# A change to a kernel

A Trainium2 kernel in Tile. Each change is traced through the code before it is run; then its result is given, and at the end why.

## The inputs

From the reference program:

~~~python
D_MODEL = 1024
BATCH = 1
SEQ = 1024
DEPTH = 1
N_META = 16
GRID_W = 64
EPS = 1e-6
MLA_HEADS = 8
MLA_NOPE = 128
MLA_ROPE = 64
MLA_V = 128
MLA_Q_RANK = 256
MLA_KV_RANK = 256
MLA_WIDTH = MLA_HEADS * MLA_V
ROPE_BASE = 10000.0
Q_BLOCK = 128
NA_HEADS = 16
NA_HEAD_DIM = 64
NA_WIDTH = NA_HEADS * NA_HEAD_DIM
NA_WIN_R = 8
NA_WIN_C = 16
D_INNER = MLA_WIDTH + NA_WIDTH
IN_SIZES = (MLA_Q_RANK, MLA_KV_RANK, MLA_ROPE, MLA_WIDTH, NA_WIDTH, NA_WIDTH, NA_WIDTH, NA_WIDTH)
D_IN_PROJ = sum(IN_SIZES)
kernel_name = "hybrid_mla_neighbourhood_attention_encoder_layer"
_drawn_inputs = setup_inputs
def setup_inputs(seed: int = 0) -> dict:
    key = jax.random.key(seed)
    ks = jax.random.split(key, 20)
    f32 = jnp.float32
    def nrm(k, shape, scale):
        return jax.random.normal(k, shape, f32) * scale
    def gain(k, shape):
        return 1.0 + 0.05 * jax.random.normal(k, shape, f32)
    return {
        "x": jax.random.normal(ks[0], (BATCH, SEQ, D_MODEL), f32),
        "meta_tokens": nrm(ks[1], (N_META, D_MODEL), 1.0),
        "norm_w": gain(ks[2], (DEPTH, D_MODEL)),
        "w_in": nrm(ks[3], (DEPTH, D_MODEL, D_IN_PROJ), D_MODEL ** -0.5),
        "q_lat_norm_w": gain(ks[4], (DEPTH, MLA_Q_RANK)),
        "kv_lat_norm_w": gain(ks[5], (DEPTH, MLA_KV_RANK)),
        "w_uq": nrm(ks[6], (DEPTH, MLA_Q_RANK, MLA_HEADS * (MLA_NOPE + MLA_ROPE)), MLA_Q_RANK ** -0.5),
        "w_ukv": nrm(ks[7], (DEPTH, MLA_KV_RANK, MLA_HEADS * (MLA_NOPE + MLA_V)), MLA_KV_RANK ** -0.5),
        "mla_qn_w": gain(ks[8], (DEPTH, MLA_NOPE)),
        "mla_qpe_w": gain(ks[9], (DEPTH, MLA_ROPE)),
        "mla_kn_w": gain(ks[10], (DEPTH, MLA_NOPE)),
        "mla_kpe_w": gain(ks[11], (DEPTH, MLA_ROPE)),
        "na_q_norm_w": gain(ks[12], (DEPTH, NA_HEAD_DIM)),
        "na_k_norm_w": gain(ks[13], (DEPTH, NA_HEAD_DIM)),
        "na_rel_bias": nrm(ks[14], (DEPTH, NA_HEADS, 2 * NA_WIN_R - 1, 2 * NA_WIN_C - 1), 0.5),
        "na_meta_bias": nrm(ks[15], (DEPTH, NA_HEADS, N_META), 0.5),
        "w_out": nrm(ks[16], (DEPTH, D_INNER, D_MODEL), D_INNER ** -0.5),
    }
def setup_inputs(seed=0):
    import zlib
    import numpy as np
    out = dict(_drawn_inputs(seed))
    spreads = {}
    factors = {'norm_w': 7.907,
     'q_lat_norm_w': 8.0,
     'kv_lat_norm_w': 8.0,
     'mla_qn_w': 8.0,
     'mla_qpe_w': 8.0,
     'mla_kn_w': 8.0,
     'mla_kpe_w': 8.0,
     'na_q_norm_w': 8.0,
     'na_k_norm_w': 8.0,
     'na_meta_bias': 5.907}
    for name, (base, spread) in spreads.items():
        noise = np.random.default_rng([zlib.crc32(name.encode()), seed]).standard_normal(out[name].shape)
        drawn = base * np.exp(spread * noise) if base else spread * noise
        out[name] = jnp.asarray(drawn.astype(out[name].dtype))
    for name, factor in factors.items():
        out[name] = (out[name] * factor).astype(out[name].dtype)
    return out
~~~

## The kernel

This version passes the check below. Parts that the changes do not touch are left out, as marked.

~~~python
from contextlib import ExitStack
import numpy as np
import concourse.bass as bass
import concourse.tile as tile
from concourse import mybir
from concourse._compat import with_exitstack
from concourse.masks import make_identity
F32 = mybir.dt.float32
F32R = mybir.dt.float32r
AF = mybir.ActivationFunctionType
ALU = mybir.AluOpType
AX = mybir.AxisListType
PSUM = bass.MemoryType.PSUM
DRAM = bass.MemoryType.DRAM
P = 128
D = 1024
NC = D // P
NT = 8
NM = 16
H = 8
NPAIR = 8
ROWS, COLS = 16, 64
# ... lines 23 to 28 left out
WI = 400
WE = 272
KS = 144
L = 1040
# ... lines 33 to 38 left out
def hybrid_layer(ctx, tc, x, meta, norm_w, w_na, w_g, w_lat, lat_w, w_uq, w_ukv, vec128, qpe_w, kpe_w,
                 na_w, rel_bias, meta_bias, w_out, c_rope, c_ropem, c_sel, c_rowmask, c_imask, out):
    nc = tc.nc
    ctx.enter_context(tc.manual_schedule(engines={mybir.EngineType.PE}))
    V, S, G, T = nc.vector, nc.scalar, nc.gpsimd, nc.tensor
    const = ctx.enter_context(tc.tile_pool(name="const", bufs=1))
    dram = ctx.enter_context(tc.tile_pool(name="dram", bufs=1, space=DRAM))
# ... lines 46 to 53 left out
    def load_bc(ap, n, name, pool=const):
        t = pool.tile([P, n], F32, name=name)
        nc.sync.dma_start(t, bass.AP(tensor=ap.tensor, offset=ap.offset, ap=[[0, P], [1, n]]))
        return t
    base_d = dram.tile([16, P, NB * ROWS], F32, name="base_d")
    g_d = dram.tile([16, P, D], F32, name="g_d")
    y_d = dram.tile([16, P, D], F32, name="y_d")
    small = ctx.enter_context(tc.tile_pool(name="small", bufs=6))
    def rstd(ss, n, cnt, np_=P):
        v = small.tile([P, n], F32, name="rs_v", tag=f"rs_v{n}")[:np_]
        y = small.tile([P, n], F32, name="rs_y", tag=f"rs_y{n}")[:np_]
        t = small.tile([P, n], F32, name="rs_t", tag=f"rs_t{n}")[:np_]
        if isinstance(cnt, float):
            G.tensor_scalar(v, ss, cnt, EPS, op0=ALU.mult, op1=ALU.add)
        else:
            G.tensor_tensor(v, ss, cnt[:np_], op=ALU.mult)
            G.tensor_scalar(v, v, EPS, None, op0=ALU.add)
        G.tensor_tensor(y, v, mhalf[:np_, :n], op=ALU.pow)
        G.tensor_tensor(t, y, y, op=ALU.mult)
        G.tensor_tensor(t, t, v, op=ALU.mult)
        G.tensor_scalar(t, t, -0.5, 1.5, op0=ALU.mult, op1=ALU.add)
        G.tensor_tensor(y, y, t, op=ALU.mult)
        return y
    def lo_of(dst, src, hi, eng=V):
        eng.tensor_tensor(dst, src, f(hi), op=ALU.subtract)
    def mm(o, l, r, start, stop):
# ... lines 80 to 88 stand in the diff
    hTl = hp.tile([P, NC, D], F32R, name="hTl")
    hM = hp.tile([P, NC, NM], F32R, name="hM")
    hMl = hp.tile([P, NC, NM], F32R, name="hMl")
    def bank(tag):
        return psA.tile([P, 512], F32, name=f"ps_{tag}", tag=tag)
    def h_of(t, lo):
# ... lines 95 to 110 stand in the diff
    def proj(acc, t, w, s0, s1, c0=0, c1=NC):
        for c in range(c0, c1):
            for a, b in ((0, 0), (0, 1), (1, 0)):
                mm(acc, h_of(t, a)[:, c, :], w[b](c)[:, s0:s1],
                   c == 0 and a == 0 and b == 0, c == NC - 1 and a == 1)
    gctx = ExitStack()
    gp = gctx.enter_context(tc.tile_pool(name="gp", bufs=2))
# ... lines 118 to 129 stand in the diff
        r = rstd(ss, 1, 1.0 / D, n)
        h = sp.tile([P, D], F32, name="h", bufs=3)[:n]
        V.scalar_tensor_tensor(h, xt, r[:, 0:1], nwb[:n], op0=ALU.mult, op1=ALU.mult)
        hn[t] = h
    def h_tr(t):
        n = P if t < NT else NM
        h = hn.pop(t)
        for hf in range(2):
            ps = bank("tr" if hf else "o").rearrange("p (c q) -> p c q", c=4)[:, :, :n]
            for c in range(4):
                tr(ps[:, c, :], h[:, (hf * 4 + c) * P:(hf * 4 + c + 1) * P])
            cs = slice(hf * 4, hf * 4 + 4)
            dh = hT[:, cs, t * P:(t + 1) * P] if t < NT else hM[:, cs, :]
            dl = hTl[:, cs, t * P:(t + 1) * P] if t < NT else hMl[:, cs, :]
            S.copy(dh, ps)
            lo_of(dl, ps, dh)
    def gate(blk, w, s0, hf):
        acc = bank("acc" if hf else "s")
        ts_ = slice(hf * 512, hf * 512 + 512)
        for c in range(NC):
            mm(acc, w[0](c)[:, s0:s0 + P], hT[:, c, ts_], c == 0, False)
            mm(acc, w[0](c)[:, s0:s0 + P], hTl[:, c, ts_], False, False)
            mm(acc, w[1](c)[:, s0:s0 + P], hT[:, c, ts_], False, c == NC - 1)
        th = gp.tile([P, 512], F32, name="th")
        S.activation(th, acc, AF.Tanh, scale=0.5)
# ... lines 155 to 170 stand in the diff
    gate(1, gw, P, 0)
    h_tr(6)
    h_tr(7)
    gate(2, gw, 2 * P, 0)
    h_tr(NT)
    for b in range(3):
        gate(b, gw, b * P, 1)
    sel = load(c_sel, [120, ROWS, P], "sel", sp1)
    selr = sp1.tile([120, ROWS, P], F32R, name="selr")
    S.copy(selr, sel)
    rmask = load(c_rowmask, [P, ROWS], "rmask", sp1)
    rb = sp1.tile([120, 16, NB], F32, name="rb")
# ... lines 183 to 185 left out
    rbh = sp1.tile([120, 16, NB], F32R, name="rbh")
    rbl = sp1.tile([120, 16, NB], F32R, name="rbl")
    S.copy(rbh, rb)
    lo_of(rbl, rb, rbh)
    base = sp1.tile([P, 16, NB, ROWS], F32, name="base")
    def bias_rows(rk):
        ps = bank("tr" if rk % 2 else "o")[:, :384].rearrange("p (h b) -> p h b", h=16)
# ... lines 193 to 195 left out
    for gr in range(1, 6):
        gw = g_load(gr)
# ... lines 198 to 210 left out
    np1 = nx.enter_context(tc.tile_pool(name="na1", bufs=1, reuse_waits="tile"))
    np2 = nx.enter_context(tc.tile_pool(name="na2", bufs=2, reuse_waits="tile"))
# ... lines 213 to 217 left out
    PT = {}
    for j in range(2):
        for k in ("hi", "lo"):
            PT[j, k] = np1.tile([P, 4 * 384], F32R, name=f"PT{j}{k}")
    st = {}
    def na_load(p):
        d = st[p] = {}
        d["w"] = w_load(lambda k: w_na[p, :, 2 * k:2 * k + 2, :], 384)
    def na_bias(p):
# ... lines 227 to 231 left out
        b7 = np2.tile([P, 2, WE], F32, name="b7", bufs=1)
        mb = metab[:, 2 * p:2 * p + 2, :]
        im = imask[:, None, :].to_broadcast([P, 2, WI])
        G.tensor_copy(b0[:, :, 0:128], bs[:, :, 128:256])
        G.tensor_copy(b0[:, :, 128:144], mb)
        G.tensor_copy(b0[:, :, 144:272], bs[:, :, 256:384])
        for o, bb, w in ((0, 0, 128), (144, 8, 128), (288, 16, 112)):
            G.tensor_tensor(bi[:, :, o:o + w], bs[:, :, bb * 16:bb * 16 + w], im[:, :, o:o + w], op=ALU.add)
        G.memset(bi[:, :, 128:144], NEG)
        G.tensor_copy(bi[:, :, 272:288], mb)
        G.tensor_copy(b7[:, :, 0:128], bs[:, :, 0:128])
        G.tensor_copy(b7[:, :, 128:144], mb)
        G.tensor_copy(b7[:, :, 144:272], bs[:, :, 128:256])
        d["bi"], d["b0"], d["b7"] = bi, b0, b7
    def v_split(dst, src, n):
        s2 = src.rearrange("p (j d) -> p j d", j=2)
        S.copy(dst[:n, 0:4:3, :], s2)
        lo_of(dst[:n, 1:3, :], s2, dst[:n, 0:4:3, :])
    def na_nat(src, n, width):
# ... lines 251 to 257 stand in the diff
        r = rstd(ss, g, 1.0 / 64, n)
        r3 = raw.rearrange("p (g d) -> p g d", g=g)
        V.tensor_tensor(r3, r3, r[:, :, None].to_broadcast([n, g, 64]), op=ALU.mult)
        return raw
    def kslot(d, k, t0, t1, meta_):
        a = d[k].rearrange("p (t k) -> p t k", k=KS)[:, t0:t1]
        return a[:, :, :NM] if meta_ else a[:, :, NM:]
    def na_meta(p):
        d = st[p]
        d["kT"] = np2.tile([P, NT * KS], F32R, name="kT")
        d["kTl"] = np2.tile([P, NT * KS], F32R, name="kTl")
        d["V"], d["q"], d["ql"], d["nat"] = {}, {}, {}, {}
        acc = bank("acc")
        proj(acc[:NM, :256], NT, d["w"], 128, 384)
        Vm = np2.tile([NM, 4, 64], F32R, name="Vm")
        v_split(Vm, acc[:NM, 128:256], NM)
        d["Vm"] = Vm
        d["natm"] = na_nat(acc[:NM, :128], NM, 128)
    def na_meta_tr(p):
        d = st[p]
        ps = bank("tr")
        tr(ps[:, :NM], d["natm"])
        pb = ps[:, None, :NM].to_broadcast([P, NT, NM])
        S.copy(kslot(d, "kT", 0, NT, True), pb)
        lo_of(kslot(d, "kTl", 0, NT, True), pb, kslot(d, "kT", 0, NT, True))
# ... lines 283 to 289 stand in the diff
        d = st[p]
        nat = d["nat"].pop(t)
        ps = bank("tr")
        tr(ps[:, :P], nat[:, :P])
        tr(ps[:, P:2 * P], nat[:, P:])
        qh = np2.tile([P, P], F32R, name="qh", bufs=4)
        ql = np2.tile([P, P], F32R, name="ql", bufs=4)
        kh, kl = kslot(d, "kT", t, t + 1, False)[:, 0], kslot(d, "kTl", t, t + 1, False)[:, 0]
        S.copy(kh, ps[:, P:2 * P])
        lo_of(kl, ps[:, P:2 * P], kh)
        S.activation(qh, ps[:, :P], AF.Copy, scale=qkwn)
        V.scalar_tensor_tensor(ql, ps[:, :P], qkwn, f(qh), op0=ALU.mult, op1=ALU.subtract)
        d["q"][t], d["ql"][t] = qh, ql
    def na_vp(p, t):
        d = st[p]
        vp = np2.tile([P, 4, 64], F32R, name="Vp", bufs=3)
        nc.sync.dma_start(f(vp[:NM]), f(d["Vm"]))
        nc.sync.dma_start(f(vp[NM:]), f(d["V"][t + 1][:112]))
# ... lines 308 to 310 left out
    def na_qk(p, t):
# ... lines 312 to 317 left out
        for j in range(2):
# ... lines 319 to 323 left out
            sb = np2.tile([P, WI], F32, name="s_sb", bufs=3)[:, :w]
# ... lines 325 to 331 left out
    def na_ptr(p, t, j):
        d = st[p]
        base_c = (t % 4) * 384
        sb = d["p", j]
        ps = bank("tr")
# ... lines 337 to 351 left out
    def na_pv(p, t):
# ... lines 353 to 378 left out
        if i == 3:
            y = np2.tile([P, 512], F32, name="y_na")
            for j in range(2):
                a, b = slice(64 * j, 64 * j + 64), slice(64 - 64 * j, 128 - 64 * j)
                S.copy(y[a], d["o"][j][b])
                V.tensor_tensor(y[a], y[a], d["o"][j][a], op=ALU.add)
            d["y"] = y
            gt = np2.tile([P, 512], F32, name="gt")
            nc.sync.dma_start(gt, g_d[8 + p, :, hf * 512:hf * 512 + 512])
            d["gt"] = gt
            r = small.tile([P, 4, 2], F32, name="nr", bufs=2)
            V.reciprocal(r, d["sum", hf])
            rw = np2.tile([P, 4, 2, 64], F32, name="nrw", bufs=1)
            V.tensor_copy(rw, r[:, :, :, None].to_broadcast([P, 4, 2, 64]))
            d["rw"] = rw
    def na_fin(p, hf):
        d = st[p]
        rp = bank("tr")
        for n in range(4):
            tr(rp[:, n * P:(n + 1) * P], d["rw"][:, n].rearrange("p a b -> p (a b)"))
        gt, y = d["gt"], d["y"]
# ... lines 400 to 418 stand in the diff
        if on(pr):
            proj(acc[:, :384], t, st[p]["w"], 0, 384, 0, 4)
        if on(b):
            na_pv(*divmod(b, NT))
        if on(a):
            na_ptr(*divmod(a, NT), 0)
        if on(pr):
            proj(acc[:, :384], t, st[p]["w"], 0, 384, 4, 6)
        if on(a):
# ... lines 428 to 443 stand in the diff
    lctx = ctx.enter_context(ExitStack())
    latp = lctx.enter_context(tc.tile_pool(name="latp", bufs=1, side="right", reuse_waits="tile"))
    mk = lctx.enter_context(tc.tile_pool(name="mk", bufs=2, side="right", reuse_waits="tile"))
    qlT = [latp.tile([P, 2, D], F32R, name=f"qlT{i}") for i in range(2)]
    klT = [latp.tile([P, 2, L], F32R, name=f"klT{i}") for i in range(2)]
    KH = latp.tile([P, L], F32R, name="KH")
    KL = latp.tile([P, L], F32R, name="KL")
    v128 = load(vec128, [P, 2], "v128", latp)
    qkw = latp.tile([P, 1], F32, name="qkw")
    V.tensor_tensor(qkw, v128[:, 0:1], v128[:, 1:2], op=ALU.mult)
    def rope_tab(dst, wb, cs, n, nt):
        for k in range(4):
            wi = (0, 1, 1, 0)[k]
            G.tensor_tensor(dst[:n, :nt, k, :], cs[:n, :nt, (0, 0, 2, 1)[k], :],
                            wb[:n, None, wi * 32:wi * 32 + 32].to_broadcast([n, nt, 32]), op=ALU.mult)
    def rope(dst, src, tab, n, nh):
        tmp = small.tile([P, nh, 64], F32, name="rope_t", tag=f"rope_t{nh}", bufs=2)[:n]
        tb = lambda k0, k1: tab[:, None, k0:k1, :].to_broadcast([n, nh, k1 - k0, 32])
        v4 = lambda a: a.rearrange("p h (k d) -> p h k d", d=32)
        G.tensor_tensor(v4(tmp)[:, :, 0:1, :], v4(src)[:, :, 1:2, :], tb(2, 3), op=ALU.mult)
        G.tensor_tensor(v4(tmp)[:, :, 1:2, :], v4(src)[:, :, 0:1, :], tb(3, 4), op=ALU.mult)
        G.tensor_tensor(v4(src), v4(src), tb(0, 2), op=ALU.mult)
        two = lambda a: a[:, :, None, :].to_broadcast([n, nh, 2, 64])
        G.tensor_tensor(dst, two(src), two(tmp), op=ALU.add)
    tabq = latp.tile([P, NT, 4, 32], F32, name="tabq")
    cnt = latp.tile([P, 2], F32, name="cnt")
    G.memset(cnt[:, 0:1], 1.0 / 256)
    G.memset(cnt[:, 1:2], 1.0 / 64)
    cq = latp.tile([P, 2, 2], F32, name="cq")
    G.memset(cq[:, :, 0:1], 1.0 / 128)
# ... lines 474 to 489 stand in the diff
        ts_ = slice(t * P, t * P + n)
        for c in range(2):
            mm(acc, lT[0][:, c, ts_], w[0][:, c, :], c == 0, False)
            mm(acc, lT[0][:, c, ts_], w[1][:, c, :], False, False)
            mm(acc, lT[1][:, c, ts_], w[0][:, c, :], False, c == 1)
    def kv_tile(h, t, bank):
        n = P if t < NT else NM
# ... lines 497 to 510 stand in the diff
        ps = bank("tr")[:, :n]
        tr(ps, st.pop(("kn", h, t)))
        kc = slice(t * P, t * P + n)
        kT = st["kT", h]
        S.copy(kT[0][:, kc], ps)
        lo_of(kT[1][:, kc], ps, kT[0][:, kc])
# ... lines 517 to 523 stand in the diff
        kpw = load_bc(kpe_w, 64, "kpw", l1)
        tabk = l1.tile([P, NT + 1, 4, 32], F32, name="tabk")
        rope_tab(tabk[:, NT:], kpw, csm, NM, 1)
        rope_tab(tabk, kpw, cs, P, NT)
        rope_tab(tabq, qpw, cs, P, NT)
        nats = {}
        def lat_nat(t, acc, q):
            n = P if t < NT else NM
            k = 1 if q else 2
            ss = small.tile([P, 2], F32, name="ssl")[:n, :k]
            sq = l2.tile([P, 320], F32, name="sql")[:n]
            S.activation(sq[:, :256], acc[:, :256], AF.Square, accum_out=ss[:, 0:1])
            if not q:
                S.activation(sq[:, 256:], acc[:, 256:], AF.Square, accum_out=ss[:, 1:2])
            r = rstd(ss, k, cnt[:, :k], n)
            nat = l2.tile([P, 320], F32, name="natl", bufs=3)[:n]
            V.tensor_scalar(nat[:, :256], acc[:, :256], r[:, 0:1], None, op0=ALU.mult)
            if not q:
                V.tensor_scalar(nat[:, 256:], acc[:, 256:], r[:, 1:2], None, op0=ALU.mult)
                kr = l2.tile([P, 1, 2, 64], F32, name="kr")[:n]
                rope(kr, nat[:, 256:].rearrange("p (h d) -> p h d", h=1), tabk[:n, t], n, 1)
                nats["r", t] = kr
            nats[q, t] = nat
        def lat_tr(t, q):
            n = P if t < NT else NM
            kc = slice(t * P, t * P + n)
            ps = bank("tr").rearrange("p (k n) -> p k n", k=4)[:, :, :n]
            nat = nats.pop((q, t))
            for k in range(2):
                tr(ps[:, k, :], nat[:, k * P:(k + 1) * P])
            if not q:
                tr(ps[:, 2, :], nats.pop(("r", t)).rearrange("p h k d -> p (h k d)"))
            dst = qlT if q else klT
            for k in range(2):
                w = lw[:, k + (0 if q else 2):][:, :1]
                S.activation(dst[0][:, k, kc], ps[:, k, :], AF.Copy, scale=w)
                V.scalar_tensor_tensor(dst[1][:, k, kc], ps[:, k, :], w, f(dst[0][:, k, kc]),
                                       op0=ALU.mult, op1=ALU.subtract)
            if not q:
# ... lines 563 to 603 stand in the diff
            s2 = sq.rearrange("p (h d) -> p h d", h=2)
            ss = small.tile([P, 2, 2], F32, name="mqss")
            V.tensor_reduce(ss[:, :, 0:1], s2[:, :, :P], axis=AX.X, op=ALU.add)
            V.tensor_reduce(ss[:, :, 1:2], s2[:, :, P:], axis=AX.X, op=ALU.add)
            r = rstd(ss.rearrange("p a b -> p (a b)"), 4, cq.rearrange("p a b -> p (a b)"))
# ... lines 609 to 615 stand in the diff
            raw, qr = st.pop(("qn", hp_, t))
            ps = mbank("tr").rearrange("p (k n) -> p k n", k=4)
# ... lines 618 to 624 stand in the diff
            lo_of(qs[64:, 2], ps[64:, 2:4, :], qs[64:, 2])
            st["q", hp_, t] = qs
        def m_qk(h, t, b):
            j = h % 2
            kT = st["kT", h]
            if b == 0:
                st["sb", h, t] = m2.tile([P, L], F32, name="m_sb", bufs=3)
                st["mx", h, t] = small.tile([P, 3], F32, name="mmx")
            qs = st["q", h // 2, t]
            c0, w = SB[b]
            s_ps = mbank("s")[:, :w]
            ks = slice(c0, c0 + w)
            mm(s_ps, qs[:, 0, j, :], kT[0][:, ks], True, False)
            mm(s_ps, qs[:, 0, j, :], kT[1][:, ks], False, False)
            mm(s_ps, qs[:, 1, j, :], kT[0][:, ks], False, False)
            mm(s_ps, qs[:, 2, j, :], KH[:, ks], False, False)
            mm(s_ps, qs[:, 2, j, :], KL[:, ks], False, True)
            V.tensor_scalar(st["sb", h, t][:, ks], s_ps, 1.0, LOW, op0=ALU.mult, op1=ALU.max,
                            accum_out=st["mx", h, t][:, b:b + 1])
        def m_exp(h, t):
            sb, mx = st["sb", h, t], st.pop(("mx", h, t))
            if t % 2 == 0:
                st["ms", h, t // 2] = small.tile([P, 2], F32, name="msum", bufs=3)
            nm = small.tile([P, 1], F32, name="mnm")
            nm2 = small.tile([P, 1], F32, name="mnm2")
            V.tensor_reduce(nm, mx, axis=AX.X, op=ALU.max)
            V.tensor_scalar(nm2, nm, -SCALE, None, op0=ALU.mult)
            S.activation(sb, sb, AF.Exp, scale=SCALE, bias=nm2, accum_out=st["ms", h, t // 2][:, t % 2:t % 2 + 1])
        def m_ptr(h, t, g):
            sb = st["sb", h, t]
            i = t % 2
            if i == 0 and g == 0:
# ... lines 657 to 674 stand in the diff
                st["o"] = mbank("o")[:, :256]
            o = st["o"]
            for k in range(k0, k1):
                n = P if k < NT else NM
                for a, b in ((0, 0), (0, 1), (1, 0)):
                    mm(o, Vt[:n, k, a, :], PTt[b][:n, k, :], k == 0 and a == 0 and b == 0, k == NT and a == 1)
            if k1 > NT:
                r = small.tile([P, 2], F32, name="mr", bufs=2)
                V.reciprocal(r, st.pop(("ms", h, blk)))
                rp = mbank("tr")[:, :256]
                for n in range(2):
                    tr(rp[:, n * P:(n + 1) * P], r[:, n:n + 1].to_broadcast([P, P]))
                qc = slice(blk * 256, blk * 256 + 256)
                gt = m2.tile([P, 256], F32, name="mgt")
                nc.sync.dma_start(gt, g_d[h, :, qc])
                V.tensor_tensor(gt, gt, rp, op=ALU.mult)
# ... lines 691 to 779 stand in the diff
    ang = np.arange(L, dtype=f32)[:, None] * inv[None, :].astype(f32)
    cos = np.cos(ang.astype(np.float64)).astype(f32)
    sin = np.sin(ang.astype(np.float64)).astype(f32)
    tab = np.stack([cos, sin, -sin], axis=1)
    real = tab[NM:].reshape(ROWS, COLS, 3, 32).transpose(1, 0, 2, 3).reshape(NT, P, 3, 32)
    c_rope = np.ascontiguousarray(real.transpose(1, 0, 2, 3))
    c_ropem = np.ascontiguousarray(tab[:NM].reshape(NM, 1, 3, 32))
    rq = np.arange(ROWS)
    r0 = np.clip(rq - WR // 2, 0, ROWS - WR)
# ... lines 789 to 809 left out
def _layout(a):
# ... lines 811 to 814 left out
    xs = a["x"][0].reshape(ROWS, COLS, D).transpose(1, 0, 2).reshape(ROWS * COLS, D)
    r = dict(
# ... lines 817 to 819 left out
        w_uq=a["w_uq"][0], w_ukv=a["w_ukv"][0],
# ... lines 821 to 830 left out
def kernel(**inputs):
# ... lines 832 to 836 left out
    for name in _ORDER:
        a = host[name]
        arrays[f"in_{name}_dram"] = a
        args.append(nc.dram_tensor(f"in_{name}_dram", a.shape, mybir.dt.from_np(a.dtype), kind="ExternalInput").ap())
    args.append(nc.dram_tensor("out_0_dram", (ROWS * COLS, D), F32, kind="ExternalOutput").ap())
# ... lines 842 to 846 left out
~~~

## The check

Each version is built for the chip and then run in the instruction-level simulator with its race detector on. The run must end, and the outputs must be finite and agree with the reference within bounds. A version can fail by a data race, a semaphore race, a deadlock, NaN or inf, wrong values, a read of memory that it has not written, or a refusal by the build. The simulator fills memory that was never written with NaN and refuses most reads of bytes that still belong to an earlier tile. Tile gives a tile its slot at its first write; tiles of one tag take their slots in the order in which the code first writes them, while other ready work may be reordered; a deadlock over slots is found when the kernel is built.

## Change 1, to the kernel above

~~~diff
--- before.py
+++ after.py
@@ -80,9 +80,9 @@
         T.matmul(o, lhsT=l, rhs=r, start=start, stop=stop, skip_group_check=True)
     def tr(o, i):
         T.transpose(out=o, in_=i, identity=ident[: i.shape[0], : i.shape[0]])
+    wp = ctx.enter_context(tc.tile_pool(name="wp", bufs=2))
     hctx = ctx.enter_context(ExitStack())
     hp = hctx.enter_context(tc.tile_pool(name="hp", bufs=1))
-    wp = hctx.enter_context(tc.tile_pool(name="wp", bufs=2))
     pctx = hctx.enter_context(ExitStack())
     psA = pctx.enter_context(tc.tile_pool(name="psA", bufs=2, space=PSUM))
     hT = hp.tile([P, NC, D], F32R, name="hT")
@@ -95,16 +95,19 @@
         if t == NT:
             return (hMl if lo else hM)
         return (hTl if lo else hT)[:, :, t * P:(t + 1) * P]
-    def w_load(src, width):
+    def w_split(src, width, engs=(G, G)):
+        wf = wp.tile([P, 2, 384], F32, name="wnf", bufs=2)[:, :, :width]
+        nc.sync.dma_start(wf, src)
+        wh = wp.tile([P, 2, 384], F32R, name="wnh", bufs=6)[:, :, :width]
+        wl = wp.tile([P, 2, 384], F32R, name="wnl", bufs=6)[:, :, :width]
+        S.copy(wh, wf)
+        for i in range(2):
+            lo_of(wl[:, i], wf[:, i], wh[:, i], engs[i])
+        return wh, wl
+    def w_load(src, width, engs=(G, G)):
         hi, lo = [], []
         for k in range(4):
-            wf = wp.tile([P, 2, 384], F32, name="wnf", bufs=2)[:, :, :width]
-            nc.sync.dma_start(wf, src(k))
-            wh = wp.tile([P, 2, 384], F32R, name="wnh", bufs=6)[:, :, :width]
-            wl = wp.tile([P, 2, 384], F32R, name="wnl", bufs=6)[:, :, :width]
-            S.copy(wh, wf)
-            for i in range(2):
-                lo_of(wl[:, i], wf[:, i], wh[:, i], G)
+            wh, wl = w_split(src(k), width, engs)
             hi.append(wh)
             lo.append(wl)
         return (lambda c: hi[c // 2][:, c % 2, :]), (lambda c: lo[c // 2][:, c % 2, :])
@@ -118,12 +121,14 @@
     sctx = ExitStack()
     sp = sctx.enter_context(tc.tile_pool(name="setup", bufs=2))
     sp1 = sctx.enter_context(tc.tile_pool(name="setup1", bufs=1))
-    nwb = load_bc(norm_w, D, "nwb", sp1)
-    hn = {}
+    hn, xs = {}, {}
+    def x_load(t):
+        n = P if t < NT else NM
+        xs[t] = sp.tile([P, D], F32, name="xt", bufs=4)[:n]
+        nc.sync.dma_start(xs[t], x[t * P:t * P + n, :] if t < NT else meta)
     def h_norm(t):
         n = P if t < NT else NM
-        xt = sp.tile([P, D], F32, name="xt", bufs=3)[:n]
-        nc.sync.dma_start(xt, x[t * P:t * P + n, :] if t < NT else meta)
+        xt = xs.pop(t)
         sq = sp.tile([P, D], F32, name="sq", bufs=1)[:n]
         ss = small.tile([P, 1], F32, name="ss1")[:n]
         S.activation(sq, xt, AF.Square, accum_out=ss)
@@ -155,16 +160,25 @@
         g2 = gp.tile([P, 512], F32, name="g2")
         V.scalar_tensor_tensor(g2, th, 1.0, acc, op0=ALU.add, op1=ALU.mult)
         nc.sync.dma_start(g_d[blk, :, ts_], g2)
-    def g_load(gr):
+    def g_load(gr, engs=(G, G)):
         w = min(384, 2048 - gr * 384)
-        return w_load(lambda k: w_g[:, 2 * k:2 * k + 2, gr * 384:gr * 384 + w], w)
+        return w_load(lambda k: w_g[:, 2 * k:2 * k + 2, gr * 384:gr * 384 + w], w, engs)
+    x_load(0)
+    x_load(1)
+    nwb = load_bc(norm_w, D, "nwb", sp1)
     h_norm(0)
-    gw = g_load(0)
-    for t in range(1, NT):
+    x_load(2)
+    h_norm(1)
+    x_load(3)
+    h_norm(2)
+    h_tr(0)
+    h_norm(3)
+    gw = g_load(0, (G, V))
+    for t in range(1, 4):
+        h_tr(t)
+    for t in range(4, NT + 1):
+        x_load(t)
         h_norm(t)
-    h_norm(NT)
-    for t in range(4):
-        h_tr(t)
     gate(0, gw, 0, 0)
     h_tr(4)
     h_tr(5)
@@ -251,7 +265,7 @@
         g = width // 64
         sq = np2.tile([P, 256], F32, name="sqn")[:n, :width]
         S.activation(sq, src, AF.Square)
-        raw = np2.tile([P, 256], F32, name="raw", bufs=3)[:n, :width]
+        raw = np2.tile([P, 256], F32, name="raw", bufs=4)[:n, :width]
         S.copy(raw, src)
         ss = small.tile([P, g], F32, name="ssn", tag=f"ssn{g}")[:n]
         V.tensor_reduce(ss, sq.rearrange("p (g d) -> p g d", g=g), axis=AX.X, op=ALU.add)
@@ -283,7 +297,7 @@
     def na_acc(p, t, acc):
         d = st[p]
         d["nat"][t] = na_nat(acc[:, :256], P, 256)
-        vt = np2.tile([P, 4, 64], F32R, name="Vt", bufs=7)
+        vt = np2.tile([P, 4, 64], F32R, name="Vt", bufs=8)
         v_split(vt, acc[:, 256:384], P)
         d["V"][t] = vt
     def na_tr(p, t):
@@ -400,19 +414,22 @@
         V.tensor_tensor(gt, gt, rp, op=ALU.mult)
         V.scalar_tensor_tensor(y, y, 0.5, gt, op0=ALU.mult, op1=ALU.mult)
         nc.sync.dma_start(y_d[8 + p, :, hf * 512:hf * 512 + 512], y)
-    LEAD = 4
+    LEAD = 5
     NSTEP = NPAIR * NT
     na_load(0)
     na_bias(0)
-    for g in range(-LEAD, NSTEP + 1):
+    for g in range(-LEAD, NSTEP + 2):
         a, b, pr = g, g - 1, g + LEAD
         on = lambda s: 0 <= s < NSTEP
         if on(pr):
             p, t = divmod(pr, NT)
             if t == 0:
                 na_meta(p)
-            if t == 3 and p + 1 < NPAIR:
-                na_load(p + 1)
+            if t == 3:
+                if p + 1 < NPAIR:
+                    na_load(p + 1)
+                else:
+                    wk = w_load(lambda k: w_lat[:, 2 * k:2 * k + 2, 256:576], 320)
             acc = bank("acc")
         if on(a):
             na_qk(*divmod(a, NT))
@@ -428,16 +445,16 @@
             na_ptr(*divmod(a, NT), 1)
         if on(pr):
             proj(acc[:, :384], t, st[p]["w"], 0, 384, 6, 8)
-        if on(pr - 1):
-            na_tr(*divmod(pr - 1, NT))
+        if on(pr - 2):
+            na_tr(*divmod(pr - 2, NT))
         if on(pr):
             na_acc(p, t, acc)
-            if t == 0:
+            if t == 1:
                 na_meta_tr(p)
             if t == 7 and p + 1 < NPAIR:
                 na_bias(p + 1)
-        if on(b) and b % 4 == 3:
-            na_fin(b // NT, b % NT // 4)
+        if on(b - 1) and (b - 1) % 4 == 3:
+            na_fin((b - 1) // NT, (b - 1) % NT // 4)
         if on(a + 1) and not edge((a + 1) % NT):
             na_vp(*divmod(a + 1, NT))
     nx.close()
@@ -474,16 +491,11 @@
     G.memset(cq[:, :, 1:2], 1.0 / 64)
     lw = load(lat_w, [P, 4], "lw", latp)
     st = {}
-    def split2(pool, src, width, name, bufs):
-        wf = pool.tile([P, 2, width], F32, name=name + "f", bufs=1)
-        nc.sync.dma_start(wf, src)
-        wh = pool.tile([P, 2, width], F32R, name=name + "h", bufs=bufs)
-        wl = pool.tile([P, 2, width], F32R, name=name + "l", bufs=bufs)
-        S.copy(wh, wf)
-        lo_of(wl, wf, wh, G)
-        return wh, wl
     def kv_load(h):
-        st["ukv", h] = split2(mk, w_ukv[:, h * 256:h * 256 + 256].rearrange("(c p) n -> p c n", p=P), 256, "ukv", 2)
+        st["ukv", h] = w_split(w_ukv[:, h * 256:h * 256 + 256].rearrange("(c p) n -> p c n", p=P), 256)
+    def q_load(hp_):
+        st["uq", hp_] = w_split(w_uq[:, hp_ * 384:hp_ * 384 + 384].rearrange("(c p) n -> p c n", p=P), 384)
+    def kv_alloc(h):
         st["kT", h] = [mk.tile([P, L], F32R, name=f"mkT{i}") for i in range(2)]
         st["V", h] = mk.tile([P, NT + 1, 2, P], F32R, name="mV")
     def lat_proj(acc, lT, t, w, n):
@@ -497,14 +509,15 @@
         acc = bank("acc")[:n, :256]
         lat_proj(acc, klT, t, st["ukv", h], n)
         vt = st["V", h][:n, t]
+        kn = mk.tile([P, P], F32, name="mkn", bufs=5)[:n]
+        S.copy(kn, acc[:, :P])
+        S.copy(vt[:, 0, :], acc[:, P:])
+        lo_of(vt[:, 1, :], acc[:, P:], vt[:, 0, :])
         sq = mk.tile([P, P], F32, name="msq")[:n, :P]
         ss = small.tile([P, 1], F32, name="mss")[:n]
-        S.activation(sq, acc[:, :P], AF.Square, accum_out=ss)
-        S.copy(vt[:, 0, :], acc[:, P:])
-        lo_of(vt[:, 1, :], acc[:, P:], vt[:, 0, :])
+        S.activation(sq, kn, AF.Square, accum_out=ss)
         r = rstd(ss, 1, 1.0 / 128, n)
-        kn = mk.tile([P, P], F32, name="mkn")[:n]
-        S.activation(kn, acc[:, :P], AF.Copy, scale=r[:, 0:1])
+        V.tensor_scalar(kn, kn, r[:, 0:1], None, op0=ALU.mult)
         st["kn", h, t] = kn
     def kv_tr(h, t, bank):
         n = P if t < NT else NM
@@ -517,7 +530,7 @@
     with ExitStack() as lx:
         l1 = lx.enter_context(tc.tile_pool(name="lat1", bufs=1, reuse_waits="tile"))
         l2 = lx.enter_context(tc.tile_pool(name="lat2", bufs=2, reuse_waits="tile"))
-        wk = w_load(lambda k: w_lat[:, 2 * k:2 * k + 2, 256:576], 320)
+        wq = w_load(lambda k: w_lat[:, 2 * k:2 * k + 2, 0:256], 256)
         cs = load(c_rope, [P, NT, 3, 32], "cs", l1)
         csm = load(c_ropem, [NM, 1, 3, 32], "csm", l1)
         qpw = load_bc(qpe_w, 64, "qpw", l1)
@@ -563,41 +576,57 @@
                 S.copy(KH[:, kc], ps[:, 2, :])
                 lo_of(KL[:, kc], ps[:, 2, :], KH[:, kc])
         kv_load(0)
+        kv_alloc(0)
         order = [NT] + list(range(NT))
-        for i in range(NT + 2):
-            if i <= NT:
-                t = order[i]
-                n = P if t < NT else NM
-                acc = bank("acc")[:n, :320]
-                proj(acc, t, wk, 0, 320)
-                lat_nat(t, acc, False)
-            if i:
-                lat_tr(order[i - 1], False)
-        wq = w_load(lambda k: w_lat[:, 2 * k:2 * k + 2, 0:256], 256)
+        for i in range(NT + 1):
+            t = order[i]
+            acc = bank("acc")[:P if t < NT else NM, :320]
+            proj(acc, t, wk, 0, 320)
+            lat_nat(t, acc, False)
+            if i >= 2:
+                lat_tr(order[i - 2], False)
+        q_load(0)
+        kv_load(1)
         for i in range(NT + 2):
             if i < NT:
                 acc = bank("s")[:, :256]
                 proj(acc, i, wq, 0, 256)
                 lat_nat(i, acc, True)
-            if i <= NT:
-                kv_tile(0, i, bank)
-            if 1 <= i:
-                kv_tr(0, i - 1, bank)
-            if 1 <= i <= NT:
-                lat_tr(i - 1, True)
+            if i < 2:
+                lat_tr(order[NT - 1 + i], False)
+            else:
+                for t in ((0, 1), (2,), (3,), (4,), (5,), (6, 7), (8,), ())[i - 2]:
+                    kv_tile(0, t, bank)
+            if i >= 4:
+                for t in ((0, 1), (2,), (3,), (4,), (5,), (6, 7))[i - 4]:
+                    kv_tr(0, t, bank)
+            if i >= 2:
+                lat_tr(i - 2, True)
+        kv_tr(0, 8, bank)
     hctx.close()
+    mqp = ctx.enter_context(tc.tile_pool(name="mqp", bufs=10, reuse_waits="tile"))
+    def y_tiles():
+        hl = []
+        for i in range(2):
+            hl.append([mqp.tile([P, 6, P], F32R, name=f"ymq{i}{k}", tag="mq") for k in range(3)])
+        return hl
+    def y_split(hl, t, pool, tag, bufs):
+        for k, (a, b) in enumerate(((0, 6), (6, 12), (12, 16))):
+            yf = pool.tile([P, 6, P], F32, name="yf", tag=tag, bufs=bufs)[:, :b - a]
+            nc.sync.dma_start(yf, y_d[a:b, :, t * P:(t + 1) * P].rearrange("k p n -> p k n"))
+            S.copy(hl[0][k][:, :b - a], yf)
+            lo_of(hl[1][k][:, :b - a], yf, hl[0][k][:, :b - a])
+        return [lambda k, i=i: hl[i][k // 6][:, k % 6, :] for i in range(2)]
     with ExitStack() as mx_:
         m2 = mx_.enter_context(tc.tile_pool(name="m2", bufs=2, reuse_waits="tile"))
         mps = mx_.enter_context(tc.tile_pool(name="mps", bufs=2, space=PSUM, reuse_waits="tile"))
         def mbank(tag):
-            return mps.tile([P, 512], F32, name=f"mps_{tag}", tag=tag, bufs={"s": 3, "o": 1}.get(tag, 2))
-        def q_load(hp_):
-            st["uq", hp_] = split2(m2, w_uq[:, hp_ * 384:hp_ * 384 + 384].rearrange("(c p) n -> p c n", p=P), 384, "uq", 1)
+            return mps.tile([P, 512], F32, name=f"mps_{tag}", tag=tag, bufs={"tr": 3, "o": 1, "acc": 2, "s": 2}.get(tag, 2))
         def q_tile(hp_, t):
             acc = mbank("acc")[:, :384]
             lat_proj(acc, qlT, t, st["uq", hp_], P)
             a2 = acc.rearrange("p (h d) -> p h d", h=2)
-            raw = m2.tile([P, 2, 192], F32, name="mqraw")
+            raw = m2.tile([P, 2, 192], F32, name="mqraw", bufs=3)
             S.copy(raw, a2)
             sq = m2.tile([P, 384], F32, name="mqsq", bufs=1)
             S.activation(sq, raw.rearrange("p h d -> p (h d)"), AF.Square)
@@ -609,7 +638,7 @@
             r = r.rearrange("p (a b) -> p a b", a=2)
             V.tensor_tensor(raw[:, :, P:], raw[:, :, P:], r[:, :, 1:2].to_broadcast([P, 2, 64]), op=ALU.mult)
             V.tensor_tensor(raw[:, :, :P], raw[:, :, :P], r[:, :, 0:1].to_broadcast([P, 2, P]), op=ALU.mult)
-            qr = m2.tile([P, 2, 2, 64], F32, name="mqr")
+            qr = m2.tile([P, 2, 2, 64], F32, name="mqr", bufs=3)
             rope(qr, raw[:, :, P:], tabq[:, t], P, 2)
             st["qn", hp_, t] = raw, qr
         def q_tr(hp_, t):
@@ -618,7 +647,7 @@
             for j in range(2):
                 tr(ps[:, j, :], raw[:, j, :P])
                 tr(ps[:, 2 + j, :], qr[:, j].rearrange("p k d -> p (k d)"))
-            qs = m2.tile([P, 3, 2, P], F32R, name="mq", bufs=10)
+            qs = mqp.tile([P, 3, 2, P], F32R, name="mq")
             S.activation(qs[:, 0], ps[:, 0:2, :], AF.Copy, scale=qkw)
             V.scalar_tensor_tensor(qs[:, 1], ps[:, 0:2, :], qkw, f(qs[:, 0]), op0=ALU.mult, op1=ALU.subtract)
             S.copy(qs[:, 2], ps[:, 2:4, :])
@@ -657,18 +686,19 @@
                 st["PT", h, t // 2] = [m2.tile([P, NT + 1, 2 * P], F32R, name=f"mPT{k}") for k in range(2)]
             PTt = st["PT", h, t // 2]
             qc = slice(i * P, (i + 1) * P)
-            if g < 2:
-                ps = mbank("tr").rearrange("p (k n) -> p k n", k=4)
-                for k in range(4):
-                    tr(ps[:, k, :], sb[:, (4 * g + k) * P:(4 * g + k + 1) * P])
-                dh, dl = (PTt[k][:, 4 * g:4 * g + 4, qc] for k in range(2))
-            else:
-                ps = mbank("tr")[:NM, :P]
-                tr(ps, sb[:, D:])
-                dh, dl = (PTt[k][:NM, NT, qc] for k in range(2))
-                del st["sb", h, t]
+            ps = mbank("tr").rearrange("p (k n) -> p k n", k=4)
+            for k in range(4):
+                tr(ps[:, k, :], sb[:, (4 * g + k) * P:(4 * g + k + 1) * P])
+            dh, dl = (PTt[k][:, 4 * g:4 * g + 4, qc] for k in range(2))
             S.copy(dh, ps)
             lo_of(dl, ps, dh)
+        def m_ptm(h, blk):
+            ps = mbank("tr")[:NM, :2 * P]
+            for i in range(2):
+                tr(ps[:, i * P:(i + 1) * P], st.pop(("sb", h, 2 * blk + i))[:, D:])
+            PTt = st["PT", h, blk]
+            S.copy(PTt[0][:NM, NT], ps)
+            lo_of(PTt[1][:NM, NT], ps, PTt[0][:NM, NT])
         def m_pv(h, blk, k0, k1):
             Vt, PTt = st["V", h], st["PT", h, blk]
             if k0 == 0:
@@ -691,89 +721,109 @@
                 y = m2.tile([P, 256], F32, name="m_y")
                 V.scalar_tensor_tensor(y, o, 0.5, gt, op0=ALU.mult, op1=ALU.mult)
                 nc.sync.dma_start(y_d[h, :, qc], y)
-        q_load(0)
         for t in range(4):
             q_tile(0, t)
-            if t:
-                q_tr(0, t - 1)
-        pend_kv, pend_q = [], [(0, 3)]
+            if t > 1:
+                q_tr(0, t - 2)
+        pend = [([], [(0, 2)]), ([], [(0, 3)])]
         NS = H * NT
-        for s in range(NS + 3):
+        wo, yT = {}, {}
+        for s in range(NS + 2):
             cur = s < NS
             h, t = divmod(s, NT)
+            if cur and t == 2 and h + 2 < H:
+                kv_load(h + 2)
+                if h % 2 == 0:
+                    q_load(h // 2 + 1)
             if cur and t == 0:
                 if h + 1 < H:
-                    kv_load(h + 1)
-                    if h % 2:
-                        q_load(h // 2 + 1)
+                    kv_alloc(h + 1)
             kv_now, q_now = [], []
+            if s == NS - 7:
+                for k in range(3):
+                    pieces = [w_split(w_out[k * P:(k + 1) * P, n * 512:n * 512 + 512].rearrange("p (c n) -> p c n", c=2), 256)
+                              for n in range(2)]
+                    wo[k] = [[pieces[n][i] for n in range(2)] for i in range(2)]
+            if s == NS - 2:
+                yT[0] = y_split(y_tiles(), 0, m2, "m_sb", 3)
             if cur and h + 1 < H:
-                kv_now = [(h + 1, k) for k in ((0,), (1,), (2,), (3,), (4,), (5, 6), (7, 8), ())[t]]
+                kv_now = [(h + 1, k) for k in ((), (), (0, 1), (2, 3), (4, 5), (6, 7, 8), (), ())[t]]
                 if h % 2:
                     q_now = [(h // 2 + 1, t)]
             if s < 4:
                 q_now = [(0, s + 4)]
             prev = divmod(s - 1, NT) if 0 <= s - 1 < NS else None
+            pend_kv, pend_q = pend.pop(0)
+            kvl = list(kv_now)
             for b in range(3):
                 if cur:
                     m_qk(h, t, b)
-                if prev:
-                    m_ptr(*prev, b)
+                if kvl:
+                    kv_tile(*kvl.pop(0), mbank)
             if cur:
                 m_exp(h, t)
-            if s >= 2 and s % 2 == 0 and (s - 2) // 2 < NS // 2:
-                hh, bb = divmod((s - 2) // 2, NT // 2)
-                m_pv(hh, bb, 0, 5)
-            if s >= 3 and s % 2 == 1 and (s - 3) // 2 < NS // 2:
-                hh, bb = divmod((s - 3) // 2, NT // 2)
-                m_pv(hh, bb, 5, 9)
-            for x_ in pend_kv:
-                kv_tr(*x_, mbank)
-            for x_ in pend_q:
-                q_tr(*x_)
-            for x_ in kv_now:
-                kv_tile(*x_, mbank)
-            for x_ in q_now:
-                q_tile(*x_)
-            pend_kv, pend_q = kv_now, q_now
+            def trs():
+                for x_ in pend_kv:
+                    kv_tr(*x_, mbank)
+                for x_ in pend_q:
+                    q_tr(*x_)
+            if prev:
+                m_ptr(*prev, 0)
+            if s % 2 == 1:
+                if s >= 3:
+                    m_pv(*divmod((s - 3) // 2, NT // 2), 4, 9)
+                if prev:
+                    m_ptr(*prev, 1)
+                for x_ in q_now:
+                    q_tile(*x_)
+                trs()
+            else:
+                for x_ in q_now:
+                    q_tile(*x_)
+                if prev:
+                    m_ptr(*prev, 1)
+                trs()
+                if s >= 2:
+                    m_pv(*divmod((s - 2) // 2, NT // 2), 0, 4)
+                    m_ptm(*divmod((s - 2) // 2, NT // 2))
+            pend.append((kv_now, q_now))
     lctx.close()
     with ExitStack() as ox:
         o1 = ox.enter_context(tc.tile_pool(name="o1", bufs=1, reuse_waits="tile"))
         o2 = ox.enter_context(tc.tile_pool(name="o2", bufs=2, reuse_waits="tile"))
-        ops = ox.enter_context(tc.tile_pool(name="ops", bufs=4, space=PSUM, reuse_waits="tile"))
-        wh, wl = [], []
-        yh, yl = {}, {}
+        ops = ox.enter_context(tc.tile_pool(name="ops", bufs=8, space=PSUM, reuse_waits="tile"))
         def y_load(t):
-            yf = o2.tile([P, 16, P], F32, name="yf", bufs=1)
-            nc.sync.dma_start(yf, y_d[:, :, t * P:(t + 1) * P].rearrange("k p n -> p k n"))
-            yh[t] = o2.tile([P, 16, P], F32R, name="yh")
-            yl[t] = o2.tile([P, 16, P], F32R, name="yl")
-            S.copy(yh[t], yf)
-            lo_of(yl[t], yf, yh[t])
-        y_load(0)
-        for k in range(16):
-            wf = o2.tile([P, D], F32, name="wof")
+            hl = y_tiles() if t % 2 == 0 else [[o2.tile([P, 6, P], F32R, name=f"yo{i}{k}", bufs=1) for k in range(3)]
+                                               for i in range(2)]
+            yT[t] = y_split(hl, t, o2, "yf", 2)
+        def out_mm(t, k):
+            for a, b in ((0, 0), (0, 1), (1, 0)):
+                for n in range(2):
+                    mm(accs[t][n], yT[t][a](k), wo[k][b][n], k == 0 and a == 0 and b == 0, k == 15 and a == 1)
+        def out_end(t):
+            xt = o2.tile([P, D], F32, name="xo", bufs=1)
+            nc.sync.dma_start(xt, x[t * P:(t + 1) * P, :])
+            for n in range(2):
+                ns = slice(n * 512, n * 512 + 512)
+                V.tensor_tensor(xt[:, ns], accs[t][n], xt[:, ns], op=ALU.add)
+                nc.sync.dma_start(out[t * P:(t + 1) * P, ns], xt[:, ns])
+        y_load(1)
+        for k in range(3, 16):
+            wf = o2.tile([P, D], F32, name="wof", bufs=3)
             nc.sync.dma_start(wf, w_out[k * P:(k + 1) * P, :])
             a = o1.tile([P, D], F32R, name=f"woh{k}")
             b = o1.tile([P, D], F32R, name=f"wol{k}")
             S.copy(a, wf)
-            lo_of(b, wf, a)
-            wh.append(a)
-            wl.append(b)
+            lo_of(b, wf, a, G if k % 3 == 0 else V)
+            wo[k] = [(w[:, :512], w[:, 512:]) for w in (a, b)]
+        accs = {}
         for t in range(NT):
-            if t + 1 < NT:
-                y_load(t + 1)
-            xt = o2.tile([P, D], F32, name="xo", bufs=1)
-            nc.sync.dma_start(xt, x[t * P:(t + 1) * P, :])
-            accs = [ops.tile([P, 512], F32, name="oacc") for _ in range(2)]
+            accs[t] = [ops.tile([P, 512], F32, name="oacc") for _ in range(2)]
             for k in range(16):
-                for a, b in ((yh, wh), (yh, wl), (yl, wh)):
-                    for n in range(2):
-                        mm(accs[n], a[t][:, k, :], b[k][:, n * 512:n * 512 + 512],
-                           k == 0 and a is yh and b is wh, k == 15 and a is yl)
-            for n in range(2):
-                V.tensor_tensor(xt[:, n * 512:n * 512 + 512], accs[n], xt[:, n * 512:n * 512 + 512], op=ALU.add)
-            nc.sync.dma_start(out[t * P:(t + 1) * P, :], xt)
+                out_mm(t, k)
+            out_end(t)
+            if t + 2 < NT:
+                y_load(t + 2)
 def _tables():
     f32 = np.float32
     inv = f32(10000.0) ** (-(np.arange(0, 64, 2, dtype=f32) / f32(64)))
~~~

### Trace

1. The hunks, in order.
- `wp` moves outside `hctx`. `w_split` is factored out, with tags `wnf` 2, `wnh` 6, `wnl` 6.
- Setup: `x_load`, `xt` 3→4, and `h_norm`/`h_tr` interleaved.
- NA: `raw` 3→4, `Vt` 7→8, LEAD 4→5, `na_tr` at `pr - 2`, `na_meta_tr` at t==1, `na_fin` one step later, `wk` loaded early.
- Latent: `kv_load`/`q_load` through `wp`, `kv_alloc`, and `kv_tile` with `mkn` bufs=5 written straight from `acc`.
- New pool `mqp` (10 slots, shared by `mq` and the y tiles), plus `y_split`.
- MLA: PSUM tags become tr 3, o 1, acc 2, s 2. `mqraw` and `mqr` go to 3, `m_ptm` is new, and the step loop is reordered with a two-deep `pend`.
- Output: 8 `oacc` banks, with `wo` partly from `wp`.

2. Setup. `h` has three slots, and `h_norm(4..8)` is traced before `h_tr(4)`. h4, h5 and h6 take the slots of tiles 1 to 3. h7 waits for `h_tr(4)`, which PE reaches after `gate(0)`. That gate reads only columns 0..511, from tiles 0..3. No PE instruction before `h_tr(4)` needs h7, so nothing cycles. `xt` 8 waits for the reads of `xt` 4, which are free to run.

3. NA with LEAD 5. `Vt[t+8]` is written at g=t+3. Under the old numbers `Vt[t+7]` was also written at g=t+3, so the slack is unchanged. `na_tr` of tile t runs at g=t-3 in both versions, so `qh` with 4 slots keeps its lifetime. For `raw`, at t==0 nat6, nat7 and natm are live, then nat6 is read and nat0 comes: three at most, against four slots. `na_meta_tr` at g=8p-4 precedes `na_qk(p,0)` at g=8p. The last `na_fin` has b-1=63, so g=65, which `NSTEP + 2` includes.

4. `wp` slots in the latent part. `wk` takes four `wnh` slots and `wq` two. `wq`'s last two and kv0 take slots from `wk` after its last projection, and q0 takes `wk`'s fourth. kv1 takes `wq`'s first slot after i=7. The first use of kv0 is at i=2 of the second loop, after the `wk` projections. At s=57 the last kv and uq weights have been read, so six pieces for `wo[0..2]` fit the six slots.

5. Space in the MLA part. `wp` is 14*3072=43008, `mqp` 30720, `m2` 62656 (12480+4608+1536+3072+36864+4096), `latp` about 45600 and `mk` 38656, in all 220640 bytes. The output part has 43008+30720+106496+18432+6144+12288+4096=221184. The earlier latent part summed, by the same method, to 66560+43008+45600+47360+8576+7424=218528 and it builds, so the allocator admits more than 208 KiB here. `const` and `small` are partly left out, so 224 KiB (229376) leaves at most 8192 bytes for them and the total cannot be closed. A refusal remains possible but is not shown.

6. `m_sb` with 3 slots. sb(2k), sb(2k+1) and sb(2k+2) are live until `m_ptm` at s=2k+2, which is three. At s=62 three `yf` tiles pass one after another through the single free slot before sb62. Their readers need six `mq` slots. Only q(3,6) and q(3,7) remain unread out of ten, so they proceed. y_d rows for tokens 0..127 of head 7 were written at s=59.

7. `pend` and `mqraw`. It starts with two entries, pops one per step and appends one, so work made at step s is transposed at s+2. q raws 2, 3 and 4 are live at s=0, which is three slots. `m_qk(0,7)` needs q7, transposed at s=5.

8. `mkn` in the MLA loop. The schedule of `kv_tile` is `((), (), (0, 1), (2, 3), (4, 5), (6, 7, 8), (), ())[t]`, and `kv_tr` comes two steps later:
- t=2: kn0, kn1 written.
- t=3: kn2, kn3 written, four live.
- t=4: kn4 takes the fifth slot. kn5 needs a sixth and waits for `kv_tr(0)`, later in this step.

Does t=4 already lock? The `acc` bank of kv5 is held by `S.copy(kn, acc[:, :P])`, but kv4's bank is released. `q_tile` for odd h takes that one. Then `m_ptr` and `trs()` run, and `kv_tr(0)` frees a slot. t=4 passes.

9. t=5 of the same head. Live at entry are kn2, kn3, kn4 and kn5. In the b loop:
- kv6: kn6 takes the fifth slot, and its bank is drained.
- kv7: its matmuls fill the other `acc` bank. kn7 finds no slot, since 2, 3, 4, 5 and 6 hold all five. The bank stays held.
- kv8: its matmuls go into kv6's bank. kn8 is behind kn7 in the tag, so this bank stays held too.

The slots can only be freed by `tr(ps, st.pop(("kn", h, t)))` for tiles 2 and 3, which `trs()` issues in this step.

10. What does PE execute before that `trs()`? s = 8h+5 is odd, so the branch runs `m_pv`, `m_ptr(*prev, 1)`, then `for x_ in q_now: q_tile(*x_)`, then `trs()`. For h=1, `if h % 2: q_now = [(h // 2 + 1, t)]` gives (1, 5) at s=13. `q_tile` begins with `acc = mbank("acc")[:, :384]` and matmuls into it. The tag has `"acc": 2`, and both banks belong to kv7 and kv8. PE is under `tc.manual_schedule(engines={mybir.EngineType.PE})`, so the transposes of kn2 and kn3 stay behind `q_tile`'s matmuls.

11. Could the circle be broken elsewhere? kn slots are read last by those transposes, and the `V.tensor_scalar` on kn does not release them. Banks need kn7 and kn8 copied. Reordering ACT or Vector work cannot help, because the missing resource is a slot that only PE frees. Head 0 escapes: at s=5 `q_now` is empty (`s < 4` fails and h is even), so `trs()` runs and frees two slots. The latent part escapes too, with fewer kn tiles live. For h=1 the circle is closed: q_tile matmul → acc bank → copy of kn7 → mkn slot → `kv_tr(2)` → PE behind q_tile.

12. Output part, briefly. `y_load(t+2)` follows tile t's matmuls, so `yo` with one buffer is free by then. The `wo[k]` pieces are [P,2,256] against a [P,512] bank, 512 columns each, within the bank limit the Trainium skill's PSUM page states.

13. Weighing. The slot circle at s=13 holds on every schedule that keeps PE in written order, and it is found while slots are given out. Space is the only rival and is unproven. The forecast is a deadlock over `mkn` slots and `acc` banks.

Verdict before the run: it deadlocks (chance of passing: 8 in 100).

### Result

The version deadlocked.

~~~text
DeadlockException: Deadlock detected!
Tile mkn_12021 (needed by I-12022, InstTensorCopy from kernel.py::513) is waiting for a slot of tag 'mkn' (without tag= or offset=, a tile's tag is its name) of pool 'mk' (bufs=5); all of that tag's slots are held by mkn_11671, mkn_11702, mkn_11831, mkn_11862, mkn_11990.
Tile wnh_14479 (needed by I-14481, InstTensorCopy from kernel.py::103) is waiting for a slot of tag 'wnh' (without tag= or offset=, a tile's tag is its name) of pool 'wp' (bufs=6); all of that tag's slots are held by wnh_10545, wnh_11499, wnh_12557, wnh_12564, wnh_13414, wnh_14472.
Tile wnf_17091 (needed by I-17092, InstDMACopy from kernel.py::100) is waiting for a slot of tag 'wnf' (without tag= or offset=, a tile's tag is its name) of pool 'wp' (bufs=2); all of that tag's slots are held by wnf_14477, wnf_15327.
Tile mps_acc_12116 (needed by I-12117, InstMatmult from kernel.py::80) is waiting for a slot of tag 'acc' of pool 'mps' (bufs=2); all of that tag's slots are held by mps_acc_12014, mps_acc_12045.
Tile mgt_12783 (needed by I-12784, InstDMACopy from kernel.py::719) is waiting for a slot of tag 'mgt' (without tag= or offset=, a tile's tag is its name) of pool 'm2' (bufs=2); all of that tag's slots are held by mgt_12334, mgt_12532.
If the tiles on a line above must be live at the same time, raise bufs= for their tag or give some of them another tag.
  line 892, in kernel: with tile.TileContext(nc, schedule_with_timeline_sim=True) as tc:
~~~

## Trying a fix

Steps 9 to 11 found it. mkn_12021 is kn7, behind the five slots of kn2 to kn6; mps_acc_12014 and mps_acc_12045 are the banks of kv7 and kv8; mps_acc_12116 belongs to `q_tile` at s=13, written ahead of `trs()`. The transposes must come first there.

~~~diff
--- before.py
+++ after.py
@@ -775,7 +775,7 @@
                 if prev:
                     m_ptr(*prev, 1)
+                trs()
                 for x_ in q_now:
                     q_tile(*x_)
-                trs()
             else:
                 for x_ in q_now:
~~~

At t=5 the transposes of kn2 and kn3 now precede `q_tile`; they need no `acc` bank and free slots for kn7 and kn8, whose copies release both banks. At t=4 only kn5 waits, so `q_tile` keeps one bank. `mqraw` still peaks at three, and no space is added. The `wnh`, `wnf` and `mgt` waits look downstream. A hidden fault in the MLA tail or output part is the main risk. Chance of passing: 77 in 100.

The patched version passed the check.

The pass bears out that putting `trs()` ahead of `q_tile` on odd steps opens the circle, and that the `wnh`, `wnf` and `mgt` waits hid no second fault; on a chip the version was not run. It cures the fault and gives up the `q_tile` matmuls as PE work before the transposes. "The transposes must come first there" is too strong: by count six `mkn` slots would leave `q_tile` a bank. The even branch keeps the old order, with one bank spare at t=4.

## Why change 1 failed

The deciding rule is that PE keeps written order under `manual_schedule`, while an `mkn` slot is freed only by its last reader, a PE transpose. A PE matmul that needs a bank must not stand ahead of those transposes when every bank waits for such a slot. The rule comes from the code and the message. In its MLA step loop the earlier kernel issued `kv_tr` one step later and before that step's `kv_tile`, so two `mkn` slots sufficed there.

On a chip. The build stops while the instructions are being ordered, so no program exists and nothing reaches a chip.

The trace in hindsight. The forecast was right. Steps 9 and 10 decided it, and they hold, as do step 11's exemptions: head 0 has an empty `q_now` at s = 5, and the latent part never has more than four kn tiles live. Step 5 rested on left-out lines of `const` and `small`. The patched version adds no space and builds, which settles that doubt: the change's pools fit as written.

To carry over. When a change delays the consumer of a tile by a step or bunches its producers, count the live tiles per tag at the fullest step. Then read the in-order PE stream for any instruction ahead of the transposes which free those tiles that needs a bank when all banks of its tag wait for copies into such tiles.
